# A change to a kernel

A Trainium2 kernel in raw Bass. Each change is traced through the code before it is run; then its result is given, and at the end why.

## The inputs

From the reference program:

~~~python
D_MODEL = 2048
BATCH = 1
SEQ = 512
DEPTH = 1
CHUNK = 64
Q_BLOCK = 128
SB_HEADS = 8
SB_HEAD_DIM = 128
SB_WIDTH = SB_HEADS * SB_HEAD_DIM
SA_HEADS = 8
SA_HEAD_DIM = 128
SA_WIDTH = SA_HEADS * SA_HEAD_DIM
IDX_HEADS = 16
IDX_DIM = 64
TOPK_MAX = 256
RMS_EPS = 1e-6
IN_WIDTH = 4 * SB_WIDTH + 4 * SA_WIDTH + IDX_HEADS * IDX_DIM + IDX_DIM + IDX_HEADS + 2 * D_MODEL
kernel_name = "hybrid_stickbreak_dsa_gated_block"
_drawn_inputs = setup_inputs
def setup_inputs(seed: int = 0) -> dict:
    key = jax.random.key(seed)
    ks = jax.random.split(key, 7)
    x = jax.random.normal(ks[0], (BATCH, SEQ, D_MODEL), jnp.float32)
    norm_gain = 1.0 + 0.01 * jax.random.normal(ks[1], (DEPTH, D_MODEL), jnp.float32)
    w_in = jax.random.normal(ks[2], (DEPTH, D_MODEL, IN_WIDTH), jnp.float32) * D_MODEL ** -0.5
    w_branch_sb = jax.random.normal(ks[3], (DEPTH, SB_WIDTH, D_MODEL), jnp.float32) * SB_WIDTH ** -0.5
    w_branch_sa = jax.random.normal(ks[4], (DEPTH, SA_WIDTH, D_MODEL), jnp.float32) * SA_WIDTH ** -0.5
    w_out = jax.random.normal(ks[5], (DEPTH, D_MODEL, D_MODEL), jnp.float32) * D_MODEL ** -0.5
    final_norm_gain = 1.0 + 0.01 * jax.random.normal(ks[6], (D_MODEL,), jnp.float32)
    return {"x": x, "norm_gain": norm_gain, "w_in": w_in, "w_branch_sb": w_branch_sb,
            "w_branch_sa": w_branch_sa, "w_out": w_out, "final_norm_gain": final_norm_gain}
def setup_inputs(seed=0):
    import zlib
    import numpy as np
    out = dict(_drawn_inputs(seed))
    spreads = {}
    factors = {'norm_gain': 3.462, 'final_norm_gain': 5.574}
    for name, (base, spread) in spreads.items():
        noise = np.random.default_rng([zlib.crc32(name.encode()), seed]).standard_normal(out[name].shape)
        drawn = base * np.exp(spread * noise) if base else spread * noise
        out[name] = __import__('jax').numpy.asarray(drawn.astype(out[name].dtype))
    for name, factor in factors.items():
        out[name] = (out[name] * factor).astype(out[name].dtype)
    return out
~~~

## The kernel

This version passes the check below. Parts that the changes do not touch are left out, as marked.

~~~python
from contextlib import ExitStack
import concourse.bass as bass
from concourse import mybir
D_MODEL, SEQ = 2048, 512
HEADS, HD = 8, 128
IDX_HEADS, IDX_DIM = 16, 64
TOPK = min(256, SEQ // 4)
EPS = 1e-6
P = 128
QT = SEQ // P
KT = D_MODEL // P
CW = 512
NS = KT // 2
RING = 4
LEAD = 2
BIG = 1e30
HIDDEN, TAKEN = -3.0e38, -3.4e38
COL_SB = 0
COL_QIX = 8 * HEADS * HD
COL_KIX = COL_QIX + IDX_HEADS * IDX_DIM
KW = IDX_DIM + IDX_HEADS
COL_GATE = COL_KIX + KW
C_QIX, C_SB, C_SA, C_GATE, C_BRANCH, C_OUT, C_END = 0, 2, 10, 18, 26, 30, 34
C_LAST = C_END - 1
SHARED = 3
WK = [SEQ - P * i for i in range(QT)]
OK = [sum(WK[:i]) for i in range(QT)]
WQ = [P * (i + 1) for i in range(QT)]
OQ = [sum(WQ[:i]) for i in range(QT)]
TRI = sum(WK)
SMALL = 1024
def build(nc, x, norm_gain, w_in, w_branch_sb, w_branch_sa, w_out, final_gain, out):
    F, R, I = mybir.dt.float32, mybir.dt.float32r, mybir.dt.int32
    ALU, ACT, AX = mybir.AluOpType, mybir.ActivationFunctionType, mybir.AxisListType
    ds = bass.ds
    place = {}
    def at(name, shape, dt, offset):
        return nc.alloc_sbuf_tensor_at(name, [P] + shape, dt, offset=offset)
    top = [(nc.sbuf_base + 31) // 32 * 32]
    def region(name, size):
        place[name] = top[0]
        top[0] += size
        return place[name]
    TILE = 4 * SEQ
# ... lines 45 to 51 left out
    region("small", SMALL)
    region("far", 4 * TRI)
    region("const", 5 * 4 * P)
    region("v_t", TILE)
    region("spare", 3 * 1024)
    assert top[0] <= nc.sbuf_usable_end, top[0]
    u_hi = at("u_hi", [KT, SEQ], R, place["u_hi"])
    u_lo = at("u_lo", [KT, SEQ], R, place["u_lo"])
    hres = at("hres", [QT, D_MODEL], F, place["u_hi"])
    area = at("area", [32, SEQ], F, place["area"])
    area_r = at("area_r", [32, SEQ], R, place["area"])
    xs = at("xs", [QT, D_MODEL], F, place["area"])
    half = place["area"] + 16 * TILE
    ixw = at("ixw", [KT, KW], F, half)
    ixw_hi = at("ixw_hi", [KT, KW], R, half + 4 * KT * KW)
    ixw_lo = at("ixw_lo", [KT, KW], R, half + 8 * KT * KW)
    stage = at("stage", [2, 2, CW], F, place["stage"])
    w_hi = at("w_hi", [RING, 2, CW], R, place["w_hi"])
    w_lo = at("w_lo", [RING, 2, CW], R, place["w_lo"])
    qh, ql, kh, kl, vh, vl = [at(n, [SEQ], R, work + i * TILE)
                              for i, n in enumerate(["qh", "ql", "kh", "kl", "vh", "vl"])]
# ... lines 73 to 75 left out
    w2 = work + 6 * TILE + 8 * TRI
    full = at("full", [2, SEQ], F, w2)
    eb = at("eb", [2, SEQ], F, w2 + 2 * TILE)
    v_t = at("v_t", [SEQ], F, place["v_t"])
    og = at("og", [SEQ], F, w2 + 4 * TILE)
    gain = at("gain", [D_MODEL], F, work)
    junk = at("junk", [D_MODEL], F, work + 4 * TILE)
# ... lines 83 to 99 left out
    ident = at("ident", [P], F, place["const"])
# ... lines 101 to 103 left out
    before = at("before", [P], F, place["const"] + 16 * P)
    cst = at("cst", [2, P], F, w2 + 4 * TILE)
    small_at = [place["small"]]
    def small(name, shape):
        size = 4
        for d in shape:
            size *= d
        small_at[0] += (size + 31) // 32 * 32
        assert small_at[0] <= place["small"] + SMALL
        return at(name, shape, F, small_at[0] - (size + 31) // 32 * 32)
# ... lines 114 to 119 left out
    proj = [nc.alloc_psum_tensor(f"proj{i}", [P, CW], F) for i in range(4)]
    attn = [nc.alloc_psum_tensor(f"attn{i}", [P, CW], F) for i in range(4)]
    o_dram = nc.dram_tensor("o_scratch", (2 * HEADS, P, SEQ), F, kind="Internal").ap()
# ... lines 123 to 128 left out
    def sem(name):
        return nc.alloc_semaphore(name)
    strip_loaded = [sem("strip_loaded0"), sem("strip_loaded1")]
    strip_hi, strip_lo, strip_used = sem("strip_hi"), sem("strip_lo"), sem("strip_used")
    proj_done, proj_free = sem("proj_done"), sem("proj_free")
    x_loaded = [sem(f"x_loaded{i}") for i in range(QT)]
    gain_loaded, ixw_loaded, consts, masks = sem("gain_loaded"), sem("ixw_loaded"), sem("consts"), sem("masks")
# ... lines 136 to 139 left out
    wix_turned, wix_ready, dist_ready, far_ready = sem("wix_turned"), sem("wix_ready"), sem("dist_ready"), sem("far_ready")
    qix_hi_ready = sem("qix_hi_ready")
    dots_done, relu_ready, relu_used, pick_step = sem("dots_done"), sem("relu_ready"), sem("relu_used"), sem("pick_step")
    v_staged, qk_hi, qk_lo = sem("v_staged"), sem("qk_hi"), sem("qk_lo")
    v_turned, v_hi, v_lo = sem("v_turned"), sem("v_hi"), sem("v_lo")
    z_done, e_step, e_ready, sp_step, sp_ready = sem("z_done"), sem("e_step"), sem("e_ready"), sem("sp_step"), sem("sp_ready")
    sp_hi, sp_lo, c_done = sem("sp_hi"), sem("sp_lo"), sem("c_done")
    w_full, w_low, av_done = sem("w_full"), sem("w_low"), sem("av_done")
    gate_exp, silu_step, o_ready, o_stored = sem("gate_exp"), sem("silu_step"), sem("o_ready"), sem("o_stored")
# ... lines 149 to 153 left out
    branch_sa_done, attn_free, mix_step, mix_ready, mix_hi, mix_lo = (
        sem("branch_sa_done"), sem("attn_free"), sem("mix_step"), sem("mix_ready"), sem("mix_hi"), sem("mix_lo"))
# ... lines 156 to 158 left out
    YV = 1280
    hg_ready, last_done = sem("hg_ready"), sem("last_done")
    SCALE = float(HD) ** -0.5
    HALVES = (slice(0, IDX_DIM), slice(IDX_DIM, P))
    def returned(t):
        return o_first[:, t, :] if t < 4 else o_in[:, (t - 4) % 8, :]
    def bank_done(eng, c, e, strips=NS, done=proj_done, m=None):
        if e < 3:
            eng.wait_ge(done, (c if m is None else m) * 3 + (e + 1))
        else:
            eng.wait_ge(strip_used, c * NS + strips)
    block = nc.Block()
    with block:
        @block.sync
        def _(sp):
# ... lines 174 to 179 left out
            def load_strip(c, s, src):
                if not (isinstance(c, int) and NS * c + s < 2):
                    sp.wait_ge(strip_lo, c * NS + (s - 1))
                sp.dma_start(stage[:, s % 2, :, :], src).then_inc(strip_loaded[s % 2], 16)
            def load_chunk(c, source, col):
                for s in range(NS):
                    load_strip(c, s, source(s)[:, :, ds(col, CW)] if not isinstance(col, int)
                               else source(s)[:, :, col:col + CW])
            def rows(w):
                return lambda s: w[:, 2 * s:2 * s + 2, :]
            def branch_rows(s):
                return (wsb if s < NS // 2 else wsa)[:, 2 * (s % (NS // 2)):2 * (s % (NS // 2)) + 2, :]
# ... lines 192 to 207 left out
        def _(pool):
# ... lines 209 to 221 left out
            for i in range(2, QT):
                pool.wait_ge(x_loaded[i], 16)
                g.tensor_tensor(xg[:, i, :], xs[:, i, :], gain[:, :], ALU.mult).then_inc(xg_ready, 1)
            pool.wait_ge(sumsq, QT)
            pool.wait_ge(xn_ready, QT)
            for i in range(QT):
                g.iota(dist_i[:, OQ[i]:OQ[i] + WQ[i]], pattern=[[-1, WQ[i]]], base=P * i,
                       channel_multiplier=1).then_inc(dist_ready, 1)
            def head(hh, v_slot, store):
                g.tensor_copy(v_t[:, :], area[:, ds(v_slot, 1), :]).then_inc(v_staged, 1)
                pool.wait_ge(o_ready, hh + 1)
                pool.dma_start(store, og[:, :]).then_inc(o_stored, 16)
                pool.wait_ge(o_stored, hh * 16 + 16)
            pool.wait_ge(proj_free, 4 * C_SA)
            pool.wait_ge(far_ready, QT)
            with pool.Fori(0, HEADS) as n:
                head(n, n + 2 * HEADS, o_dram[ds(n, 1)].rearrange("a p s -> p (a s)"))
            def outputs_back(j):
                dst = o_first[:, :, :] if j == 0 else o_in[:, 4 * ((j - 1) % 2):4 * ((j - 1) % 2) + 4, :]
                pool.dma_start(dst, o_dram[4 * j:4 * j + 4].rearrange("a p s -> p a s")).then_inc(o_loaded[j], 16)
            outputs_back(0)
            pool.wait_ge(proj_free, 4 * C_GATE)
            with pool.Fori(0, 2) as a:
                with pool.Fori(0, 4) as b:
                    n = a * 4 + b
                    head(n + HEADS, b * 8 + a + 4, o_dram[ds(n + HEADS, 1)].rearrange("a p s -> p (a s)"))
            pool.wait_ge(av_done, 2 * HEADS)
            outputs_back(1)
            outputs_back(2)
            pool.wait_ge(o_lo, 8)
            outputs_back(3)
            pool.wait_ge(strip_used, NS * C_OUT)
            pool.dma_start(hres[:, :, :], x[0].rearrange("(i p) d -> p i d", p=P)).then_inc(res_loaded, 16)
            pool.dma_start(fgain[:, :], final_gain.rearrange("(a d) -> a d", a=1).to_broadcast([P, D_MODEL])
                           ).then_inc(fgain_loaded, 16)
        @block.scalar
        def _(act):
            A = nc.scalar.activation
            def split_hi(c, s):
                act.wait_ge(strip_loaded[s % 2], c * (16 * NS // 2) + 16 * (s // 2 + 1))
                if not (isinstance(c, int) and NS * c + s < RING):
                    act.wait_ge(strip_used, c * NS + (s - RING + 1))
                A(w_hi[:, s % RING, :, :], stage[:, s % 2, :, :], ACT.Copy).then_inc(strip_hi, 1)
            def chunk(c, steps=()):
                for s in range(NS):
                    split_hi(c, s + LEAD)
                    if s < len(steps) and steps[s]:
                        steps[s]()
            def apart():
                act.nop(nofuse=True)
            def evacuate(c, dst):
                for e in range(4):
                    bank_done(act, c, e)
                    apart()
                    A(dst(e), proj[e][:, :], ACT.Copy).then_inc(proj_free, 1)
            def turned_u_high(i):
                for j in range(4):
                    act.wait_ge(xt_done, 4 * i + j + 1)
                    A(u_hi[:, 4 * j:4 * j + 4, P * i:P * i + P],
                      attn[j][:, :].rearrange("p (t s) -> p t s", t=4), ACT.Copy).then_inc(u_hi_ready, 1)
            nc.scalar.preload_act_table_set("sqrt_and_others")
            for i in range(QT):
# ... lines 284 to 312 left out
            def relu_step(qi, s):
                def f():
                    for h in (2 * s, 2 * s + 1):
                        n = IDX_HEADS * (qi - 1) + h
                        act.wait_ge(dots_done, n + 1)
                        if n >= 2:
                            act.wait_ge(relu_used, n - 1)
                        A(relu[:, n % 2, 0:WQ[qi]], attn[h % 4][:, 0:WQ[qi]], ACT.Relu).then_inc(relu_ready, 1)
                return f
# ... lines 322 to 324 left out
                evacuate(c, lambda e: area[:, 4 * (c - C_SB) + e, :])
                if qi < QT:
                    relu_step(qi, NS - 1)()
            with act.Fori(C_SB + 4, C_SA) as c:
                chunk(c)
                evacuate(c, lambda e: area[:, ds(c * 4 + (e - 4 * C_SB), 1), :])
            def stage_qk(hh, q_slot, k_slot):
                def f():
                    act.wait_ge(strip_used, hh * NS + (NS * C_SA - NS + 3))
                    apart()
                    A(qh[:, :], area[:, ds(q_slot, 1), :], ACT.Copy, scale=SCALE).then_inc(qk_hi, 1)
                    A(kh[:, :], area[:, ds(k_slot, 1), :], ACT.Copy).then_inc(qk_hi, 1)
                return f
            def v_high(hh):
                act.wait_ge(v_turned, hh + 1)
                A(vh[:, :], attn[3][:, :], ACT.Copy).then_inc(v_hi, 1)
            def gate_exp_z(hh, z_slot):
                act.wait_ge(v_staged, hh + 1)
                apart()
                A(og[:, :], area[:, ds(z_slot, 1), :], ACT.Exp, scale=-1.0).then_inc(gate_exp, 1)
            def sb_steps(n):
                def e_tile(i):
                    w = WK[i]
                    act.wait_ge(z_done, n * 4 + i + 1)
                    if i >= 2:
                        act.wait_ge(sp_ready, n * 4 + i - 1)
                    t = eb[:, i % 2, 0:w]
                    A(t, attn[i][:, 0:w], ACT.Abs).then_inc(e_step, 1)
                    act.wait_ge(e_step, n * 8 + 2 * i + 1)
                    A(t, t, ACT.Exp, scale=-1.0).then_inc(e_step, 1)
                    act.wait_ge(e_step, n * 8 + 2 * i + 2)
                    A(t, t, ACT.Ln, bias=1.0).then_inc(e_ready, 1)
                def sp_high(i):
                    act.wait_ge(sp_ready, n * 4 + i + 1)
                    A(x_hi[:, OK[i]:OK[i] + WK[i]], full[:, i % 2, 0:WK[i]], ACT.Copy).then_inc(sp_hi, 1)
                def weights(i):
                    w = WK[i]
                    if i == 0:
                        act.wait_ge(c_done, n * 4 + 4)
                    if i >= 2:
                        act.wait_ge(w_low, n * 4 + i - 1)
                    A(full[:, i % 2, 0:w], attn[i][:, 0:w], ACT.Exp).then_inc(w_full, 1)
                    A(x_hi[:, OK[i]:OK[i] + w], attn[i][:, 0:w], ACT.Exp).then_inc(w_full, 1)
                def s1():
                    v_high(n)
                    e_tile(0)
                    e_tile(1)
                def s2():
                    sp_high(0)
                    e_tile(2)
                    sp_high(1)
                def s3():
                    e_tile(3)
                    sp_high(2)
                    sp_high(3)
                def s5():
                    weights(0)
                    weights(1)
                def s6():
                    weights(2)
                    weights(3)
                return [stage_qk(n, n, n + HEADS), s1, s2, s3,
                        lambda: gate_exp_z(n, n + 3 * HEADS), s5, s6]
            with act.Fori(0, HEADS) as n:
                c = n + C_SA
                chunk(c, sb_steps(n))
                act.wait_ge(v_staged, n + 1)
                act.wait_ge(qk_lo, n * 2 + 2)
                act.wait_ge(silu_step, n * 3 + 3)
                evacuate(c, lambda e: area[:, ds(n + 8 * e, 1), :])
            def sa_steps(n, slot):
                hh = n + HEADS
                def probs(i):
                    act.wait_ge(max_ready, n * 4 + i + 1)
                    t = p_sa[:, OQ[i]:OQ[i] + WQ[i]]
                    A(t, t, ACT.Exp, bias=nmax[:, i:i + 1],
                      accum_out=psum_p[:, i:i + 1]).then_inc(p_exp, 1)
                def turned_high(i):
                    if i == 0:
                        act.wait_ge(pt_done, n * 4 + 4)
                    A(x_hi[:, OK[i]:OK[i] + WK[i]], attn[i][:, 0:WK[i]], ACT.Copy).then_inc(pt_hi, 1)
                def s2():
                    probs(0)
                    probs(1)
                def s3():
                    probs(2)
                    probs(3)
                def s5():
                    for i in range(QT):
                        turned_high(i)
                return [stage_qk(hh, slot(0), slot(1)), lambda: v_high(hh), s2, s3,
                        lambda: gate_exp_z(hh, slot(3)), s5]
            with act.Fori(0, 2) as a:
                with act.Fori(0, 4) as b:
                    n = a * 4 + b
                    chunk(n + C_GATE, sa_steps(n, lambda kind: b * 8 + a + 2 * kind))
                    act.wait_ge(v_staged, n + HEADS + 1)
                    act.wait_ge(qk_lo, n * 2 + 2 * HEADS + 2)
                    act.wait_ge(silu_step, n * 3 + 3 * HEADS + 3)
                    evacuate(n + C_GATE, lambda e: area[:, ds(b * 8 + a + 2 * e, 1), :])
            def o_high(ts):
                def f():
                    for t in ts:
                        if t % 4 == 0:
                            act.wait_ge(o_loaded[t // 4], 16)
                        if t == 0:
                            act.wait_ge(strip_used, NS * C_BRANCH)
                        A(u_hi[:, t, :], returned(t), ACT.Copy).then_inc(o_hi, 1)
                return f
            def sigmoid_steps(c):
                def f(e):
                    def g():
                        t = area[:, 8 * (c - C_BRANCH) + 2 * e:8 * (c - C_BRANCH) + 2 * e + 2, :] \
                            if isinstance(c, int) else area[:, ds(c * 8 + (2 * e - 8 * C_BRANCH), 2), :]
                        A(t, t, ACT.Sigmoid).then_inc(sigmoid_ready, 1)
                    return g
                return [f(e) for e in range(4)]
            def mix_high(c):
                for e in range(4):
                    d = c * 4 + (e - 4 * C_BRANCH)
                    act.wait_ge(mix_ready, d + 1)
                    apart()
                    A(area_r[:, ds(d * 2, 1), :], mix[:, e, :], ACT.Copy).then_inc(mix_hi, 1)
# ... lines 448 to 486 left out
        def _(dve):
            V = nc.vector
            def split_lo(c, s):
                dve.wait_ge(strip_hi, c * NS + (s + 1))
                V.tensor_tensor(w_lo[:, s % RING, :, :], stage[:, s % 2, :, :],
                                w_hi[:, s % RING, :, :].bitcast(F), ALU.subtract).then_inc(strip_lo, 1)
            def chunk(c, steps=()):
                for s in range(NS):
                    split_lo(c, s + LEAD)
                    if s < len(steps) and steps[s]:
                        steps[s]()
            def rsqrt(cols, k, first):
                def step(ins):
                    ins.then_inc(norm_step, 1)
# ... lines 501 to 518 left out
            def turned_u_low(i):
                for j in range(4):
                    dve.wait_ge(u_hi_ready, 4 * i + j + 1)
                    V.tensor_tensor(u_lo[:, 4 * j:4 * j + 4, P * i:P * i + P],
                                    attn[j][:, :].rearrange("p (t s) -> p t s", t=4),
                                    u_hi[:, 4 * j:4 * j + 4, P * i:P * i + P].bitcast(F),
                                    ALU.subtract).then_inc(u_lo_ready, 1)
# ... lines 526 to 584 left out
            ROUNDS = TOPK // 8
            PICK = 2 * ROUNDS + 2
# ... lines 587 to 602 left out
                def step(s, qi=qi):
                    def f():
                        if qi >= 2:
                            for r in range(ROUNDS // NS):
                                pick_round(qi - 1, ROUNDS // NS * s + r)
                        if qi < QT:
                            score_step(qi, s)
                    return f
# ... lines 611 to 613 left out
            def qk_low(hh, q_slot, k_slot):
                def f():
                    dve.wait_ge(qk_hi, hh * 2 + 2)
                    V.scalar_tensor_tensor(ql[:, :], area[:, ds(q_slot, 1), :], SCALE, qh[:, :].bitcast(F),
                                           ALU.mult, ALU.subtract).then_inc(qk_lo, 1)
                    V.tensor_tensor(kl[:, :], area[:, ds(k_slot, 1), :], kh[:, :].bitcast(F),
                                    ALU.subtract).then_inc(qk_lo, 1)
                return f
            def v_low(hh):
                dve.wait_ge(v_hi, hh + 1)
                V.tensor_tensor(vl[:, :], attn[3][:, :], vh[:, :].bitcast(F), ALU.subtract).then_inc(v_lo, 1)
            def silu(hh, z_slot):
                dve.wait_ge(gate_exp, hh + 1)
                V.tensor_scalar(og[:, :], og[:, :], 1.0, None, ALU.add).then_inc(silu_step, 1)
                dve.wait_ge(silu_step, hh * 3 + 1)
                V.reciprocal(og[:, :], og[:, :]).then_inc(silu_step, 1)
                dve.wait_ge(silu_step, hh * 3 + 2)
                V.tensor_tensor(og[:, :], og[:, :], area[:, ds(z_slot, 1), :], ALU.mult).then_inc(silu_step, 1)
            def gated(hh):
                dve.wait_ge(av_done, hh + 1)
                dve.wait_ge(silu_step, hh * 3 + 3)
                V.tensor_tensor(og[:, :], attn[0][:, :], og[:, :], ALU.mult).then_inc(o_ready, 1)
            def sb_steps(n):
                def softplus(i):
                    w = WK[i]
                    dve.wait_ge(e_ready, n * 4 + i + 1)
                    if i >= 2:
                        dve.wait_ge(sp_lo, n * 4 + i - 1)
                    V.scalar_tensor_tensor(full[:, i % 2, 0:w], attn[i][:, 0:w], 0.0, eb[:, i % 2, 0:w],
                                           ALU.max, ALU.add).then_inc(sp_step, 1)
                    dve.wait_ge(sp_step, n * 4 + i + 1)
                    t = full[:, i % 2, 0:P]
                    V.tensor_tensor(t, t, before[:, :], ALU.mult).then_inc(sp_ready, 1)
                def sp_low(i):
                    w = WK[i]
                    dve.wait_ge(sp_hi, n * 4 + i + 1)
                    V.tensor_tensor(x_lo[:, OK[i]:OK[i] + w], full[:, i % 2, 0:w],
                                    x_hi[:, OK[i]:OK[i] + w].bitcast(F), ALU.subtract).then_inc(sp_lo, 1)
                def weights_low(i):
                    w = WK[i]
                    dve.wait_ge(w_full, n * 8 + 2 * i + 2)
                    V.tensor_tensor(x_lo[:, OK[i]:OK[i] + w], full[:, i % 2, 0:w],
                                    x_hi[:, OK[i]:OK[i] + w].bitcast(F), ALU.subtract).then_inc(w_low, 1)
                def s1():
                    v_low(n)
                    softplus(0)
                    softplus(1)
                def s2():
                    sp_low(0)
                    softplus(2)
                    sp_low(1)
                def s3():
                    softplus(3)
                    sp_low(2)
                    sp_low(3)
                def s5():
                    weights_low(0)
                    weights_low(1)
                def s6():
                    weights_low(2)
                    weights_low(3)
                return [qk_low(n, n, n + HEADS), s1, s2, s3,
                        lambda: silu(n, n + 3 * HEADS), s5, s6, lambda: gated(n)]
            with dve.Fori(0, HEADS) as n:
                chunk(n + C_SA, sb_steps(n))
            def sa_steps(n, slot):
                hh = n + HEADS
                def logits(i):
                    w = WQ[i]
                    t = p_sa[:, OQ[i]:OQ[i] + w]
                    dve.wait_ge(z_done, hh * 4 + i + 1)
                    V.scalar_tensor_tensor(t, far[:, OQ[i]:OQ[i] + w], slope[:, ds(n, 1)], attn[i][:, 0:w],
                                           ALU.mult, ALU.add).then_inc(lg_ready, 1)
                    dve.wait_ge(lg_ready, n * 4 + i + 1)
                    V.tensor_reduce(nmax[:, i:i + 1], t, AX.X, ALU.max, negate=True).then_inc(max_ready, 1)
                def normalize(i):
                    dve.wait_ge(p_exp, n * 4 + i + 1)
                    V.reciprocal(pinv[:, i:i + 1], psum_p[:, i:i + 1]).then_inc(inv_ready, 1)
                    dve.wait_ge(inv_ready, n * 4 + i + 1)
                    t = p_sa[:, OQ[i]:OQ[i] + WQ[i]]
                    V.tensor_scalar(t, t, pinv[:, i:i + 1], None, ALU.mult).then_inc(p_ready, 1)
                def turned_low(i):
                    dve.wait_ge(pt_hi, n * 4 + i + 1)
                    V.tensor_tensor(x_lo[:, OK[i]:OK[i] + WK[i]], attn[i][:, 0:WK[i]],
                                    x_hi[:, OK[i]:OK[i] + WK[i]].bitcast(F), ALU.subtract).then_inc(w_low, 1)
                def s1():
                    v_low(hh)
                    logits(0)
                    logits(1)
                def s2():
                    logits(2)
                    logits(3)
                def s3():
                    normalize(0)
                    normalize(1)
                def s4():
                    normalize(2)
                    normalize(3)
                    silu(hh, slot(3))
                def s5():
                    for i in range(QT):
                        turned_low(i)
                return [qk_low(hh, slot(0), slot(1)), s1, s2, s3, s4, s5, None, lambda: gated(hh)]
# ... lines 717 to 721 left out
            def o_low(ts):
                def f():
                    for t in ts:
                        dve.wait_ge(o_hi, t + 1)
                        V.tensor_tensor(u_lo[:, t, :], returned(t), u_hi[:, t, :].bitcast(F),
                                        ALU.subtract).then_inc(o_lo, 1)
                return f
            def slot_of(c, e, lo):
                if isinstance(c, int):
                    return slice(8 * (c - C_BRANCH) + 2 * e + lo, 8 * (c - C_BRANCH) + 2 * e + lo + 1)
                return ds(c * 8 + (2 * e + lo - 8 * C_BRANCH), 1)
            def mix_sb(c):
                m = c - C_BRANCH
                def f():
                    for e in range(4):
                        bank_done(dve, c, e, strips=NS // 2)
                        dve.wait_ge(sigmoid_ready, m * 4 + e + 1)
                        V.tensor_tensor(mix[:, e, :], proj[e][:, :], area[:, slot_of(c, e, 0), :],
                                        ALU.mult).then_inc(proj_free, 1)
                return f
# ... lines 742 to 799 left out
        def _(pe):
            def mm3(out_, a_hi, a_lo, b_hi, b_lo, start, stop, free=False):
                nc.tensor.matmul(out_, a_hi, b_hi, start=start, stop=False, skip_group_check=free)
                nc.tensor.matmul(out_, a_hi, b_lo, start=False, stop=False, skip_group_check=free)
                return nc.tensor.matmul(out_, a_lo, b_hi, start=False, stop=stop, skip_group_check=free)
            def strip(c, s, first, last, tokens=False, banks=proj, free_of=None, done=proj_done,
                      ready=None):
                pe.wait_ge(strip_lo, c * NS + (s + 1))
                if ready:
                    ready(2 * s + 1)
                for e in range(4):
                    for j in range(2):
                        t = 2 * s + j
                        st, en = first and j == 0, last and j == 1
                        if st and free_of is not None:
                            free_of(e)
                        cols = slice(P * e, P * e + P)
                        r = s % RING
                        if tokens:
                            m = mm3(banks[e][:, :], area_r[:, 2 * t, cols], area_r[:, 2 * t + 1, cols],
                                    w_hi[:, r, j, :], w_lo[:, r, j, :], st, en)
                        else:
                            m = mm3(banks[e][:, :], w_hi[:, r, j, cols], w_lo[:, r, j, cols],
                                    u_hi[:, t, :], u_lo[:, t, :], st, en)
                        if en and e < 3:
                            m.then_inc(done, 1)
                m.then_inc(strip_used, 1)
            def chunk(c, steps=(), tokens=False, ready=None):
                def bank_free(e):
                    if tokens and not isinstance(c, int):
                        pe.wait_ge(h_ready, c * 4 + (e - 3 - 4 * C_OUT))
                    elif not (isinstance(c, int) and c == 0):
                        pe.wait_ge(proj_free, c * 4 + (e - 3))
                    elif e == 3:
                        pe.wait_ge(kix_lo_ready, 2)
                for s in range(NS):
                    strip(c, s, s == 0, s == NS - 1, tokens, free_of=bank_free, ready=ready)
                    if s < len(steps) and steps[s]:
                        steps[s]()
# ... lines 839 to 864 left out
            def turn_wix():
                pe.wait_ge(kw_copied, 1)
                for i in range(QT):
                    m = nc.tensor.transpose(attn[0][:, KW * i:KW * i + KW], kw_t[0:KW, P * i:P * i + P],
                                            ident[0:KW, 0:KW])
                m.then_inc(wix_turned, 1)
# ... lines 871 to 873 left out
            def dots(qi, s):
                def f():
                    for h in (2 * s, 2 * s + 1):
                        n = IDX_HEADS * (qi - 1) + h
                        if n == 0:
                            pe.wait_ge(kix_lo_ready, 2)
                            pe.wait_ge(wix_ready, 1)
                            pe.wait_ge(proj_free, 4 * C_SB)
                        if n >= 4:
                            pe.wait_ge(relu_ready, n - 3)
                        q = area_r[:, 16 + h, P * qi:P * qi + P]
                        o_ = attn[h % 4][:, 0:WQ[qi]]
                        nc.tensor.matmul(o_, q, kix_lo[:, 0:WQ[qi]], start=True, stop=False)
                        nc.tensor.matmul(o_, q, kix_hi[:, 0:WQ[qi]], start=False, stop=True).then_inc(dots_done, 1)
                return f
            for c in range(C_SB, C_SB + 4):
                qi = c - C_SB + 1
                chunk(c, [dots(qi, s) for s in range(NS)] if qi < QT else ())
            with pe.Fori(C_SB + 4, C_SA) as c:
                chunk(c)
            def turn_v(hh):
                pe.wait_ge(v_staged, hh + 1)
                for i in range(QT):
                    m = nc.tensor.transpose(attn[3][:, P * i:P * i + P], v_t[:, P * i:P * i + P], ident[:, :])
                m.then_inc(v_turned, 1)
            def times_v(hh):
                pe.wait_ge(w_low, hh * 4 + 4)
                for i in range(QT):
                    k = slice(OK[i], OK[i] + WK[i])
                    v = slice(P * i, P * i + P)
                    m = mm3(attn[0][:, P * i:SEQ], vh[:, v], vl[:, v], x_hi[:, k], x_lo[:, k],
                            i == 0, i == QT - 1)
                m.then_inc(av_done, 1)
            def sb_steps(n):
                def z(i):
                    k = slice(P * i, P * i + P)
                    mm3(attn[i][:, 0:WK[i]], kh[:, k], kl[:, k], qh[:, P * i:SEQ], ql[:, P * i:SEQ],
                        True, True, True).then_inc(z_done, 1)
                def s0():
                    turn_v(n)
                    pe.wait_ge(qk_lo, n * 2 + 2)
                    for i in range(3):
                        z(i)
                def s1():
                    pe.wait_ge(v_lo, n + 1)
                    z(3)
                def s4():
                    pe.wait_ge(sp_lo, n * 4 + 4)
                    for i in range(QT):
                        for j in range(i, QT):
                            o_ = attn[i][:, P * (j - i):WK[i]]
                            a = neg_tri if i == j else neg_one
                            for part in (x_lo, x_hi):
                                nc.tensor.matmul(o_, a[:, :], part[:, OK[j]:OK[j] + WK[j]],
                                                 start=False, stop=False, skip_group_check=True)
                        nc.tensor.matmul(attn[i][:, 0:P], big_ident[:, :], neg_tri[:, :], start=False, stop=True,
                                         skip_group_check=True).then_inc(c_done, 1)
                return [s0, s1, None, None, s4, None, lambda: times_v(n)]
            pe.wait_ge(consts, 5)
            with pe.Fori(0, HEADS) as n:
                chunk(n + C_SA, sb_steps(n))
            def sa_steps(n):
                hh = n + HEADS
                def lg(i):
                    q = slice(P * i, P * i + P)
                    mm3(attn[i][:, 0:WQ[i]], qh[:, q], ql[:, q], kh[:, 0:WQ[i]], kl[:, 0:WQ[i]],
                        True, True).then_inc(z_done, 1)
                def s0():
                    turn_v(hh)
                    pe.wait_ge(qk_lo, hh * 2 + 2)
                    for i in range(3):
                        lg(i)
                def s1():
                    pe.wait_ge(v_lo, hh + 1)
                    lg(3)
                def s4():
                    pe.wait_ge(p_ready, n * 4 + 4)
                    for i in range(QT):
                        for q in range(i, QT):
                            m = nc.tensor.transpose(attn[i][:, P * (q - i):P * (q - i) + P],
                                                    p_sa[:, OQ[q] + P * i:OQ[q] + P * i + P], ident[:, :])
                        m.then_inc(pt_done, 1)
                return [s0, s1, None, None, s4, None, lambda: times_v(hh)]
            with pe.Fori(0, 2) as a:
                with pe.Fori(0, 4) as b:
                    n = a * 4 + b
                    chunk(n + C_GATE, sa_steps(n))
            def branch_chunk(c):
                m_ = c - C_BRANCH
                def sb_free(e):
                    pe.wait_ge(proj_free, c * 4 + (e - 3))
                def sa_free(e):
                    if isinstance(c, int):
                        pe.wait_ge(o_ready, 2 * HEADS)
                    else:
                        pe.wait_ge(attn_free, m_ * 4 + (e - 3))
                ready = (lambda t: pe.wait_ge(o_lo, t + 1)) if isinstance(c, int) else None
                for s in range(NS):
                    h = NS // 2
                    if s < h:
                        strip(c, s, s == 0, s == h - 1, free_of=sb_free, ready=ready)
                    else:
                        strip(c, s, s == h, s == NS - 1, banks=attn, free_of=sa_free, done=branch_sa_done,
                              ready=ready)
            branch_chunk(C_BRANCH)
            with pe.Fori(C_BRANCH + 1, C_OUT) as c:
                branch_chunk(c)
            chunk(C_OUT, tokens=True, ready=lambda t: pe.wait_ge(mix_lo, t + 1))
            with pe.Fori(C_OUT + 1, C_LAST) as c:
                chunk(c, tokens=True)
            for s in range(SHARED):
                strip(C_LAST, s, s == 0, False, tokens=True,
                      free_of=lambda e: pe.wait_ge(h_ready, 4 * (C_LAST - 1 - C_OUT) + e + 1))
            for i in range(QT):
                for t in range(2 * SHARED, KT):
                    if i == 0 and t % 2 == 0:
                        pe.wait_ge(strip_lo, NS * C_LAST + t // 2 + 1)
                    cols = slice(P * i, P * i + P)
                    m = mm3(proj[i][:, :], area_r[:, 2 * t, cols], area_r[:, 2 * t + 1, cols],
                            last_hi[:, t - 2 * SHARED, :], last_lo[:, t - 2 * SHARED, :], False, t == KT - 1)
                m.then_inc(last_done, 1)
_INS = ["x", "norm_gain", "w_in", "w_branch_sb", "w_branch_sa", "w_out", "final_norm_gain"]
def kernel(**inputs):
# ... lines 997 to 1002 left out
    for name in _INS:
        a = np.ascontiguousarray(inputs[name])
        arrays[f"in_{name}"] = a
        args.append(nc.dram_tensor(f"in_{name}", a.shape, mybir.dt.from_np(a.dtype), kind="ExternalInput").ap())
    args.append(nc.dram_tensor("out_h", (1, SEQ, D_MODEL), mybir.dt.float32, kind="ExternalOutput").ap())
# ... lines 1008 to 1011 left out
~~~

## The check

Each version is built for the chip and then run in the instruction-level simulator with its race detector on. The run must end, and the outputs must be finite and agree with the reference within bounds. A version can fail by a data race, a semaphore race, a deadlock, NaN or inf, wrong values, a read of memory that it has not written, or a refusal by the build. The simulator fills memory that was never written with NaN and refuses most reads of bytes that still belong to an earlier tile.

## Change 1, to the kernel above

~~~diff
--- before.py
+++ after.py
@@ -52,14 +52,14 @@
     region("small", SMALL)
     region("far", 4 * TRI)
     region("const", 5 * 4 * P)
-    region("v_t", TILE)
-    region("spare", 3 * 1024)
+    region("spare", 5 * 1024)
     assert top[0] <= nc.sbuf_usable_end, top[0]
     u_hi = at("u_hi", [KT, SEQ], R, place["u_hi"])
     u_lo = at("u_lo", [KT, SEQ], R, place["u_lo"])
     hres = at("hres", [QT, D_MODEL], F, place["u_hi"])
     area = at("area", [32, SEQ], F, place["area"])
     area_r = at("area_r", [32, SEQ], R, place["area"])
+    area4 = at("area4", [4, 8, SEQ], F, place["area"])
     xs = at("xs", [QT, D_MODEL], F, place["area"])
     half = place["area"] + 16 * TILE
     ixw = at("ixw", [KT, KW], F, half)
@@ -76,7 +76,6 @@
     w2 = work + 6 * TILE + 8 * TRI
     full = at("full", [2, SEQ], F, w2)
     eb = at("eb", [2, SEQ], F, w2 + 2 * TILE)
-    v_t = at("v_t", [SEQ], F, place["v_t"])
     og = at("og", [SEQ], F, w2 + 4 * TILE)
     gain = at("gain", [D_MODEL], F, work)
     junk = at("junk", [D_MODEL], F, work + 4 * TILE)
@@ -140,8 +139,7 @@
     wix_turned, wix_ready, dist_ready, far_ready = sem("wix_turned"), sem("wix_ready"), sem("dist_ready"), sem("far_ready")
     qix_hi_ready = sem("qix_hi_ready")
     dots_done, relu_ready, relu_used, pick_step = sem("dots_done"), sem("relu_ready"), sem("relu_used"), sem("pick_step")
-    v_staged, qk_hi, qk_lo = sem("v_staged"), sem("qk_hi"), sem("qk_lo")
-    v_turned, v_hi, v_lo = sem("v_turned"), sem("v_hi"), sem("v_lo")
+    og_free, qk_hi, qk_lo, v_hi, v_lo = sem("og_free"), sem("qk_hi"), sem("qk_lo"), sem("v_hi"), sem("v_lo")
     z_done, e_step, e_ready, sp_step, sp_ready = sem("z_done"), sem("e_step"), sem("e_ready"), sem("sp_step"), sem("sp_ready")
     sp_hi, sp_lo, c_done = sem("sp_hi"), sem("sp_lo"), sem("c_done")
     w_full, w_low, av_done = sem("w_full"), sem("w_low"), sem("av_done")
@@ -167,6 +165,8 @@
             eng.wait_ge(done, (c if m is None else m) * 3 + (e + 1))
         else:
             eng.wait_ge(strip_used, c * NS + strips)
+    SA_LOOPS = ((0, 4), (4, 6), (6, HEADS))
+    V_LOOP = 4
     block = nc.Block()
     with block:
         @block.sync
@@ -227,24 +227,21 @@
             for i in range(QT):
                 g.iota(dist_i[:, OQ[i]:OQ[i] + WQ[i]], pattern=[[-1, WQ[i]]], base=P * i,
                        channel_multiplier=1).then_inc(dist_ready, 1)
-            def head(hh, v_slot, store):
-                g.tensor_copy(v_t[:, :], area[:, ds(v_slot, 1), :]).then_inc(v_staged, 1)
+            pool.wait_ge(consts, 5)
+            pool.nop(nofuse=True).then_inc(og_free, 1)
+            def store_head(hh):
                 pool.wait_ge(o_ready, hh + 1)
-                pool.dma_start(store, og[:, :]).then_inc(o_stored, 16)
+                pool.dma_start(o_dram[ds(hh, 1)].rearrange("a p s -> p (a s)"), og[:, :]).then_inc(o_stored, 16)
                 pool.wait_ge(o_stored, hh * 16 + 16)
-            pool.wait_ge(proj_free, 4 * C_SA)
-            pool.wait_ge(far_ready, QT)
+                pool.nop(nofuse=True).then_inc(og_free, 1)
             with pool.Fori(0, HEADS) as n:
-                head(n, n + 2 * HEADS, o_dram[ds(n, 1)].rearrange("a p s -> p (a s)"))
+                store_head(n)
             def outputs_back(j):
                 dst = o_first[:, :, :] if j == 0 else o_in[:, 4 * ((j - 1) % 2):4 * ((j - 1) % 2) + 4, :]
                 pool.dma_start(dst, o_dram[4 * j:4 * j + 4].rearrange("a p s -> p a s")).then_inc(o_loaded[j], 16)
             outputs_back(0)
-            pool.wait_ge(proj_free, 4 * C_GATE)
-            with pool.Fori(0, 2) as a:
-                with pool.Fori(0, 4) as b:
-                    n = a * 4 + b
-                    head(n + HEADS, b * 8 + a + 4, o_dram[ds(n + HEADS, 1)].rearrange("a p s -> p (a s)"))
+            with pool.Fori(HEADS, 2 * HEADS) as hh:
+                store_head(hh)
             pool.wait_ge(av_done, 2 * HEADS)
             outputs_back(1)
             outputs_back(2)
@@ -274,6 +271,12 @@
                     bank_done(act, c, e)
                     apart()
                     A(dst(e), proj[e][:, :], ACT.Copy).then_inc(proj_free, 1)
+            def evacuate_rows(c, dst):
+                for i in range(QT):
+                    bank_done(act, c, i)
+                    apart()
+                    d = dst(slice(P * i, P * i + P))
+                    A(d, proj[i][:, :].rearrange("p (h d) -> p h d", h=4), ACT.Copy).then_inc(proj_free, 1)
             def turned_u_high(i):
                 for j in range(4):
                     act.wait_ge(xt_done, 4 * i + j + 1)
@@ -325,7 +328,10 @@
                 evacuate(c, lambda e: area[:, 4 * (c - C_SB) + e, :])
                 if qi < QT:
                     relu_step(qi, NS - 1)()
-            with act.Fori(C_SB + 4, C_SA) as c:
+            with act.Fori(C_SB + 4, C_SB + 6) as c:
+                chunk(c)
+                evacuate_rows(c, lambda cols: area[:, ds(c * 4 - 4 * C_SB, 4), cols])
+            with act.Fori(C_SB + 6, C_SA) as c:
                 chunk(c)
                 evacuate(c, lambda e: area[:, ds(c * 4 + (e - 4 * C_SB), 1), :])
             def stage_qk(hh, q_slot, k_slot):
@@ -335,11 +341,10 @@
                     A(qh[:, :], area[:, ds(q_slot, 1), :], ACT.Copy, scale=SCALE).then_inc(qk_hi, 1)
                     A(kh[:, :], area[:, ds(k_slot, 1), :], ACT.Copy).then_inc(qk_hi, 1)
                 return f
-            def v_high(hh):
-                act.wait_ge(v_turned, hh + 1)
-                A(vh[:, :], attn[3][:, :], ACT.Copy).then_inc(v_hi, 1)
+            def v_high(v_slot):
+                A(vh[:, :], area[:, ds(v_slot, 1), :], ACT.Copy).then_inc(v_hi, 1)
             def gate_exp_z(hh, z_slot):
-                act.wait_ge(v_staged, hh + 1)
+                act.wait_ge(og_free, hh + 1)
                 apart()
                 A(og[:, :], area[:, ds(z_slot, 1), :], ACT.Exp, scale=-1.0).then_inc(gate_exp, 1)
             def sb_steps(n):
@@ -366,7 +371,7 @@
                     A(full[:, i % 2, 0:w], attn[i][:, 0:w], ACT.Exp).then_inc(w_full, 1)
                     A(x_hi[:, OK[i]:OK[i] + w], attn[i][:, 0:w], ACT.Exp).then_inc(w_full, 1)
                 def s1():
-                    v_high(n)
+                    v_high(n + 2 * HEADS)
                     e_tile(0)
                     e_tile(1)
                 def s2():
@@ -385,13 +390,17 @@
                     weights(3)
                 return [stage_qk(n, n, n + HEADS), s1, s2, s3,
                         lambda: gate_exp_z(n, n + 3 * HEADS), s5, s6]
-            with act.Fori(0, HEADS) as n:
-                c = n + C_SA
-                chunk(c, sb_steps(n))
-                act.wait_ge(v_staged, n + 1)
-                act.wait_ge(qk_lo, n * 2 + 2)
-                act.wait_ge(silu_step, n * 3 + 3)
-                evacuate(c, lambda e: area[:, ds(n + 8 * e, 1), :])
+            for first, end in SA_LOOPS:
+                with act.Fori(first, end) as n:
+                    c = n + C_SA
+                    chunk(c, sb_steps(n))
+                    act.wait_ge(v_lo, n + 1)
+                    act.wait_ge(qk_lo, n * 2 + 2)
+                    act.wait_ge(silu_step, n * 3 + 3)
+                    if first == V_LOOP:
+                        evacuate_rows(c, lambda cols: area4[:, :, ds(n, 1), cols].rearrange("p h a d -> p h (a d)"))
+                    else:
+                        evacuate(c, lambda e: area[:, ds(n + 8 * e, 1), :])
             def sa_steps(n, slot):
                 hh = n + HEADS
                 def probs(i):
@@ -412,13 +421,13 @@
                 def s5():
                     for i in range(QT):
                         turned_high(i)
-                return [stage_qk(hh, slot(0), slot(1)), lambda: v_high(hh), s2, s3,
+                return [stage_qk(hh, slot(0), slot(1)), lambda: v_high(slot(2)), s2, s3,
                         lambda: gate_exp_z(hh, slot(3)), s5]
             with act.Fori(0, 2) as a:
                 with act.Fori(0, 4) as b:
                     n = a * 4 + b
                     chunk(n + C_GATE, sa_steps(n, lambda kind: b * 8 + a + 2 * kind))
-                    act.wait_ge(v_staged, n + HEADS + 1)
+                    act.wait_ge(v_lo, n + HEADS + 1)
                     act.wait_ge(qk_lo, n * 2 + 2 * HEADS + 2)
                     act.wait_ge(silu_step, n * 3 + 3 * HEADS + 3)
                     evacuate(n + C_GATE, lambda e: area[:, ds(b * 8 + a + 2 * e, 1), :])
@@ -619,9 +628,9 @@
                     V.tensor_tensor(kl[:, :], area[:, ds(k_slot, 1), :], kh[:, :].bitcast(F),
                                     ALU.subtract).then_inc(qk_lo, 1)
                 return f
-            def v_low(hh):
+            def v_low(hh, v_slot):
                 dve.wait_ge(v_hi, hh + 1)
-                V.tensor_tensor(vl[:, :], attn[3][:, :], vh[:, :].bitcast(F), ALU.subtract).then_inc(v_lo, 1)
+                V.tensor_tensor(vl[:, :], area[:, ds(v_slot, 1), :], vh[:, :].bitcast(F), ALU.subtract).then_inc(v_lo, 1)
             def silu(hh, z_slot):
                 dve.wait_ge(gate_exp, hh + 1)
                 V.tensor_scalar(og[:, :], og[:, :], 1.0, None, ALU.add).then_inc(silu_step, 1)
@@ -655,7 +664,7 @@
                     V.tensor_tensor(x_lo[:, OK[i]:OK[i] + w], full[:, i % 2, 0:w],
                                     x_hi[:, OK[i]:OK[i] + w].bitcast(F), ALU.subtract).then_inc(w_low, 1)
                 def s1():
-                    v_low(n)
+                    v_low(n, n + 2 * HEADS)
                     softplus(0)
                     softplus(1)
                 def s2():
@@ -697,7 +706,7 @@
                     V.tensor_tensor(x_lo[:, OK[i]:OK[i] + WK[i]], attn[i][:, 0:WK[i]],
                                     x_hi[:, OK[i]:OK[i] + WK[i]].bitcast(F), ALU.subtract).then_inc(w_low, 1)
                 def s1():
-                    v_low(hh)
+                    v_low(hh, slot(2))
                     logits(0)
                     logits(1)
                 def s2():
@@ -802,7 +811,7 @@
                 nc.tensor.matmul(out_, a_hi, b_hi, start=start, stop=False, skip_group_check=free)
                 nc.tensor.matmul(out_, a_hi, b_lo, start=False, stop=False, skip_group_check=free)
                 return nc.tensor.matmul(out_, a_lo, b_hi, start=False, stop=stop, skip_group_check=free)
-            def strip(c, s, first, last, tokens=False, banks=proj, free_of=None, done=proj_done,
+            def strip(c, s, first, last, tokens=None, banks=proj, free_of=None, done=proj_done,
                       ready=None):
                 pe.wait_ge(strip_lo, c * NS + (s + 1))
                 if ready:
@@ -815,7 +824,10 @@
                             free_of(e)
                         cols = slice(P * e, P * e + P)
                         r = s % RING
-                        if tokens:
+                        if tokens == "u":
+                            m = mm3(banks[e][:, :], u_hi[:, t, cols], u_lo[:, t, cols],
+                                    w_hi[:, r, j, :], w_lo[:, r, j, :], st, en)
+                        elif tokens == "mixed":
                             m = mm3(banks[e][:, :], area_r[:, 2 * t, cols], area_r[:, 2 * t + 1, cols],
                                     w_hi[:, r, j, :], w_lo[:, r, j, :], st, en)
                         else:
@@ -824,9 +836,9 @@
                         if en and e < 3:
                             m.then_inc(done, 1)
                 m.then_inc(strip_used, 1)
-            def chunk(c, steps=(), tokens=False, ready=None):
+            def chunk(c, steps=(), tokens=None, ready=None):
                 def bank_free(e):
-                    if tokens and not isinstance(c, int):
+                    if tokens == "mixed" and not isinstance(c, int):
                         pe.wait_ge(h_ready, c * 4 + (e - 3 - 4 * C_OUT))
                     elif not (isinstance(c, int) and c == 0):
                         pe.wait_ge(proj_free, c * 4 + (e - 3))
@@ -889,14 +901,12 @@
             for c in range(C_SB, C_SB + 4):
                 qi = c - C_SB + 1
                 chunk(c, [dots(qi, s) for s in range(NS)] if qi < QT else ())
-            with pe.Fori(C_SB + 4, C_SA) as c:
+            with pe.Fori(C_SB + 4, C_SB + 6) as c:
+                chunk(c, tokens="u")
+            with pe.Fori(C_SB + 6, C_SA) as c:
                 chunk(c)
-            def turn_v(hh):
-                pe.wait_ge(v_staged, hh + 1)
-                for i in range(QT):
-                    m = nc.tensor.transpose(attn[3][:, P * i:P * i + P], v_t[:, P * i:P * i + P], ident[:, :])
-                m.then_inc(v_turned, 1)
             def times_v(hh):
+                pe.wait_ge(v_lo, hh + 1)
                 pe.wait_ge(w_low, hh * 4 + 4)
                 for i in range(QT):
                     k = slice(OK[i], OK[i] + WK[i])
@@ -910,13 +920,9 @@
                     mm3(attn[i][:, 0:WK[i]], kh[:, k], kl[:, k], qh[:, P * i:SEQ], ql[:, P * i:SEQ],
                         True, True, True).then_inc(z_done, 1)
                 def s0():
-                    turn_v(n)
                     pe.wait_ge(qk_lo, n * 2 + 2)
-                    for i in range(3):
+                    for i in range(QT):
                         z(i)
-                def s1():
-                    pe.wait_ge(v_lo, n + 1)
-                    z(3)
                 def s4():
                     pe.wait_ge(sp_lo, n * 4 + 4)
                     for i in range(QT):
@@ -928,10 +934,11 @@
                                                  start=False, stop=False, skip_group_check=True)
                         nc.tensor.matmul(attn[i][:, 0:P], big_ident[:, :], neg_tri[:, :], start=False, stop=True,
                                          skip_group_check=True).then_inc(c_done, 1)
-                return [s0, s1, None, None, s4, None, lambda: times_v(n)]
+                return [s0, None, None, None, s4, None, lambda: times_v(n)]
             pe.wait_ge(consts, 5)
-            with pe.Fori(0, HEADS) as n:
-                chunk(n + C_SA, sb_steps(n))
+            for first, end in SA_LOOPS:
+                with pe.Fori(first, end) as n:
+                    chunk(n + C_SA, sb_steps(n), tokens="u" if first == V_LOOP else None)
             def sa_steps(n):
                 hh = n + HEADS
                 def lg(i):
@@ -939,13 +946,9 @@
                     mm3(attn[i][:, 0:WQ[i]], qh[:, q], ql[:, q], kh[:, 0:WQ[i]], kl[:, 0:WQ[i]],
                         True, True).then_inc(z_done, 1)
                 def s0():
-                    turn_v(hh)
                     pe.wait_ge(qk_lo, hh * 2 + 2)
-                    for i in range(3):
+                    for i in range(QT):
                         lg(i)
-                def s1():
-                    pe.wait_ge(v_lo, hh + 1)
-                    lg(3)
                 def s4():
                     pe.wait_ge(p_ready, n * 4 + 4)
                     for i in range(QT):
@@ -953,7 +956,7 @@
                             m = nc.tensor.transpose(attn[i][:, P * (q - i):P * (q - i) + P],
                                                     p_sa[:, OQ[q] + P * i:OQ[q] + P * i + P], ident[:, :])
                         m.then_inc(pt_done, 1)
-                return [s0, s1, None, None, s4, None, lambda: times_v(hh)]
+                return [s0, None, None, None, s4, None, lambda: times_v(hh)]
             with pe.Fori(0, 2) as a:
                 with pe.Fori(0, 4) as b:
                     n = a * 4 + b
@@ -978,11 +981,11 @@
             branch_chunk(C_BRANCH)
             with pe.Fori(C_BRANCH + 1, C_OUT) as c:
                 branch_chunk(c)
-            chunk(C_OUT, tokens=True, ready=lambda t: pe.wait_ge(mix_lo, t + 1))
+            chunk(C_OUT, tokens="mixed", ready=lambda t: pe.wait_ge(mix_lo, t + 1))
             with pe.Fori(C_OUT + 1, C_LAST) as c:
-                chunk(c, tokens=True)
+                chunk(c, tokens="mixed")
             for s in range(SHARED):
-                strip(C_LAST, s, s == 0, False, tokens=True,
+                strip(C_LAST, s, s == 0, False, tokens="mixed",
                       free_of=lambda e: pe.wait_ge(h_ready, 4 * (C_LAST - 1 - C_OUT) + e + 1))
             for i in range(QT):
                 for t in range(2 * SHARED, KT):
~~~

### Trace

1. Hunks in order.
   - Regions: `v_t` (TILE = 2048) and `spare` (3072) become `spare` (5120). `area4` [4,8,SEQ] is added over `area`, and the `v_t` tensor goes.
   - Semaphores: `v_staged` and `v_turned` go, `og_free` comes. `SA_LOOPS` and `V_LOOP` are added.
   - Pool: `head` becomes `store_head`, without the copy, and `og_free` is raised by nops.
   - ACT: adds `evacuate_rows`. The loop over chunks 6..9 splits into 6,7 and 8,9. `v_high` reads `area`, and `gate_exp_z` waits on `og_free`. Head loops split 0-4, 4-6, 6-8, with `v_lo` waits before evacuation.
   - DVE: `v_low` reads `area`.
   - PE: `tokens` is None, "u" or "mixed". `turn_v` goes, `times_v` waits on `v_lo`, and all four score products move to `s0`.

2. Space: 2048 + 3072 = 5120 = 5 * 1024, so `top[0]` ends where it did. `area4` has 4*8*512 elements, the same as 32*512, so slot 8h+n is `area4[:, h, n]`. Users of `spare` in left-out lines cannot be seen. The region only grew.

3. Layout of V for the first branch. Chunk 2 starts at slot 0 with `4 * (c - C_SB) + e`, so q is chunks 2,3, k is 4,5, v is 6,7 and z is 8,9. With "u", `mm3(banks[e], u_hi[:, t, cols], ..., w_hi[:, r, j, :])` gives bank e = tokens 128e.. by 512 columns, four heads of 128. The evacuation sends head h, columns d, to slot 4c-8+h at columns 128i+d. For c=6 that is slots 16..19; for c=7, 20..23. Head n reads slot n+16. The deleted transposes put tokens of block i on partitions and d at columns 128i+d, and `times_v` takes `vh[:, v]` with that slice. The layouts agree.

4. Second branch. Chunk 10+n wrote slot n+8e. Consumer: `b * 8 + a + 2 * kind`. V has kind 2, so the slots are 8b+4 and 8b+5, filled at n=4 and n=5, which is exactly loop (4,6). At n=4, `area4[:, :, ds(n,1), cols]` names slots 4, 12, 20, 28, head h = b at 8b+4. At n=5 it names 5, 13, 21, 29. Loops 0-4 and 6-8 carry q, k and z transposed as before. ACT and PE both switch on `first == V_LOOP`, so they agree chunk by chunk.

5. Legality. The stationary operand is 128x128 and the moving one 128x512, both R, and the output is one 2 KiB bank. The ACT input is [P,4,128] from PSUM and the output [P,4,128] in SBUF. The rearrange "p h a d -> p h (a d)" merges a dim of size 1 with a stride unrelated to d. `o_dram[ds(hh, 1)].rearrange("a p s -> p (a s)")` merges a size-1 dim whose stride is P*SEQ in the same way. `v_low` has two SBUF inputs, both starting at partition 0, so the Trainium skill's hazard for inputs in different quadrants does not arise.

6. Bank handshakes. Under "u", `m.then_inc(done, 1)` still fires for e<3 and `strip_used` once per strip; `evacuate_rows` gives four `proj_free` per chunk. At c=6 the PE waits `proj_free` >= 24+e-3, the count as before. `bank_free` tests "mixed" with a register c only for chunks after C_OUT; "u" falls to `proj_free`. For c=6, the slots 16..19 were read by `dots` in chunks 2..4. The evacuation waits `proj_done` of chunk 6, and MATMULs complete in program order (the Trainium skill's TensorE page), so those reads are over.

7. The pool copy is gone: does anything overwrite `vh` while `times_v(n-1)` reads it? `v_high(n)` has no wait of its own. Before it, ACT ran the evacuation of chunk n-1, whose last bank waits `strip_used >= c * NS + 8`. `times_v(n-1)` is issued after strip 6, ahead of strip 7, so it has completed at that count. `vl` is written after `v_hi >= hh+1`, behind the same point. For head 8 the previous evacuation is that of head 7. For head 0 the evacuation of chunk 9 stands in front.

8. `turn_v` also held the PE behind `v_staged`, hence behind `o_ready` of the earlier head. Does `z(0)` of head n now overwrite `attn[0]` while `gated(n-1)` reads it? The PE waits `pe.wait_ge(qk_lo, n * 2 + 2)`. DVE issues `qk_low(n)` after `gated(n-1)` at step 7 of the previous chunk, and the skill gives VectorE a strict FIFO with each instruction waiting for the earlier pipe to drain. Increments are attached to those instructions, so `gated` is done. `qk_low` reaches the count for n=1 at 4, and for hh=8 at 18.

9. `attn[3]`: `z(3)` moved to `s0`. The former readers `v_high` and `v_low` no longer touch the bank. The readers left from head n-1 are ACT `weights(3)` or `turned_high(3)` and, in the second branch, DVE `turned_low(3)`. `qk_hi` of head n is behind the ACT ones and `qk_lo` behind the DVE one. For head 0, the relu reads of `attn` precede `qk_hi` on ACT. `z(3)` uses start=True, so its bits are fresh for the later `start=False` accumulation.

10. `qh`/`kh` reuse: `stage_qk` waits for strip 2 of the previous chunk. All products now sit before strip 1, so the wait covers more than it needs.

11. Area slots: V is now read by ACT and DVE directly. Before the overwrite ACT waits `v_lo >= n+1` (n+9 in the second branch), plus `qk_lo` and `silu_step`. For n=4 the rows evacuation writes slots 4, 12, 20, 28, the four tensors of head 4 only, all retired by those waits. In the gate loop the slots 8b+a+2e are head n's own.

12. `og`: `og_free` is 1 after `consts >= 5`, and 2 after head 0's DMA has reached `o_stored` 16. `gate_exp_z(0)` needs 1, head 1 needs 2, head 15 needs 16, which comes after head 14's store. Only Pool increments, each nop behind a full DMA count, so the nop's weakness as a completion signal for engine work does not bite. `cst` shares `og`'s bytes; its readers are in left-out lines, with `consts` 5 the count the PE also trusts.

13. The `far_ready` wait is gone. Does an early user overlap? The writer of `far` is left out. The first consumer is `logits`, in chunk 18. If DVE wrote it, later `strip_lo` increments go to PE, back through `strip_used` to ACT and `v_hi` to DVE; if ACT wrote it, `v_hi` orders it. `vh` and `og` writes of head 0 are likewise behind `strip_used` of chunk 9, which follows DVE strips of chunk 9. DVE's work of chunks 2..5 lies ahead of that.

14. Deadlock check at head n: PE `s0` needs `qk_lo`, which needs `qk_hi` (ACT step 0), which needs an earlier strip. ACT `s1` starts without a wait and DVE `v_low` follows. `times_v` needs `v_lo` (DVE step 1) and `w_low` (step 6 in the first branch, step 5 in the second). The gate at step 4 needs the previous head's store, which rests only on the previous chunk. No cycle appears. The pool's second loop 8..15 waits `o_ready` 9..16, all supplied.

15. The ACT code puts `apart()` between a wait and a register-addressed activation. `v_high` has no wait directly before it, the `split_hi` activation comes first, and `evacuate_rows` keeps `apart()`.

16. Weighing: no fault was found. The riskiest new access is the unguarded `vh` write in `v_high`, closed by the `strip_used` wait for bank 3 in the preceding evacuation. Next is `z(0)` on `attn[0]`, closed by `pe.wait_ge(qk_lo, n * 2 + 2)`. What remains open is aliasing in left-out lines. The forecast is a pass.

Verdict before the run: it passes the check (chance of passing: 87 in 100).

### Result

The version read memory that it had not written, or went out of bounds.

~~~text
RuntimeError: Attempt to read data for sbuf tensor area_52 (id: 9) accessed memory that's potentially conflicting with
  - area4_54 (line 38, 
~~~

## Trying a fix

The message says that a read through `area` met bytes conflicting with `area4`; it is cut after "line 38", so it names no slot or reader. The change allocates `area4` over `area`, and only the evacuation of heads 4 and 5 writes through it: slots 4, 12, 20, 28 and 5, 13, 21, 29. The second branch reads them through `area`, for head 8 slots 4 (`stage_qk`'s neighbours are 0 and 2) in `v_high` and then `v_low`. The slot numbers in step 4 are right, but the bytes still belong to the other tensor. A repair has to write V through the tensor that its readers name. Splitting `area`'s slot dim into 4 by 8 gives the same addresses. Renaming the readers instead would break slots still written through `area`. The other `evacuate_rows` call already writes through `area`.

~~~diff
--- before.py
+++ after.py
@@ -60,5 +60,4 @@
     area = at("area", [32, SEQ], F, place["area"])
     area_r = at("area_r", [32, SEQ], R, place["area"])
-    area4 = at("area4", [4, 8, SEQ], F, place["area"])
     xs = at("xs", [QT, D_MODEL], F, place["area"])
     half = place["area"] + 16 * TILE
@@ -399,5 +398,6 @@
                     act.wait_ge(silu_step, n * 3 + 3)
                     if first == V_LOOP:
-                        evacuate_rows(c, lambda cols: area4[:, :, ds(n, 1), cols].rearrange("p h a d -> p h (a d)"))
+                        area_heads = area[:, :, :].rearrange("p (h n) d -> p h n d", h=4)
+                        evacuate_rows(c, lambda cols: area_heads[:, :, ds(n, 1), cols].rearrange("p h a d -> p h (a d)"))
                     else:
                         evacuate(c, lambda e: area[:, ds(n + 8 * e, 1), :])
~~~

The write now belongs to `area`, the tensor that `v_high` and `v_low` read, so the named conflict has no second tensor left. Slot 8h+n and the 128 columns at 128i keep their addresses, and no count, wait or space total moves. The new risk is register indexing of a rearranged view; `o_dram[ds(hh, 1)]` shows register indexing on a DRAM access pattern, but ahead of its rearrange. A race or wrong value later in the second branch may have been hidden. A pass is likely. Chance of passing: 83 in 100.

The patched version passed the check.

The run confirms that writing heads 4 and 5 through a view of `area` removes the refusal and that the rest of the change passes with it; it was not run on a chip. The patch only quiets the check: addresses, waits and order stay as they were, so a chip would be given the same accesses. It gives up only the name `area4`. Which instruction made the refused read, `v_high` or another, no run shows.

## Why change 1 failed

The rule comes from the check's text and the message: bytes written under one tensor name still belong to that tensor, and most reads of them under another are refused. Before the change V was written under `area` and copied into `v_t` from `area`, so no second name came between. A chip sees only addresses, and the two tensors start at the same offset with 4*8*512 = 32*512 elements, so this alias alone would not harm it.

On a chip. Only the checker objects to this; by the code and the pages no harm to the result on a chip follows (not run).

The trace in hindsight. Step 16 went wrong: "no fault was found" and the forecast of a pass are false. Steps 2 and 4 are right about sizes, slots and layout, but they stopped short. Step 2 settled `area4` with "the same as 32*512", and step 4 matched writer and reader by slot number. Both assumed that equal addresses were enough. The name under which the bytes are written was never compared with the name under which they are read, although both were printed.

For `area_r`, by contrast, `mix_high` writes that name and the PE reads it. Step 16 then left only "aliasing in left-out lines" open, although this alias was printed.

Step 8 also overstated the VectorE drain: the Trainium skill says an instruction that is not held starts earlier. The FIFO order stands, but not that each instruction waits for an empty pipe. No failure came from it, and the patched version passed with those lines unchanged. Step 12's "each nop behind a full DMA count" is false for the first nop, which follows only `pool.wait_ge(consts, 5)`; no failure came from that either.

To carry over. Where two tensors share bytes, check that each read uses the name under which those bytes were last written, since this simulator tracks ownership by tensor even where the addresses match.
